# A change to a kernel

A Trainium2 kernel in Tile. Each change is traced through the code before it is run; then its result is given, and at the end why.

## The inputs

From the reference program:

~~~python
D_MODEL = 1024
BATCH = 1
SEQ = 128
DEPTH = 1
DEC_BATCH = 1
DEC_SEQ = 1024
PAST_LEN = 128
GRID_W = 64
N_DIR = 2
RWKV_HEADS = 8
RWKV_HEAD_DIM = 64
RWKV_WIDTH = RWKV_HEADS * RWKV_HEAD_DIM
DECAY_LORA = 64
ICLR_LORA = 64
GATE_LORA = 128
MLSTM_HEADS = 4
MLSTM_HEAD_DIM = 128
MLSTM_WIDTH = MLSTM_HEADS * MLSTM_HEAD_DIM
MLSTM_CHUNK = 64
D_FF = 2816
RMS_EPS = 1e-6
RWKV_GN_EPS = 64e-5
MLSTM_GN_EPS = 1e-5
DECAY_SCALE = 0.606531
RWKV_COLS = 3 * RWKV_WIDTH + N_DIR * DECAY_LORA + N_DIR * ICLR_LORA + GATE_LORA
MLSTM_COLS = 4 * MLSTM_WIDTH + 2 * N_DIR * MLSTM_HEADS
GATE_COLS = 2 * D_MODEL
IN_COLS = RWKV_COLS + MLSTM_COLS + GATE_COLS
kernel_name = 'bidir_rwkv7_mlstm_prefix_dit_step'
_first_inputs = setup_inputs
_narrow_inputs = setup_inputs
~~~

The reference program's inputs, by name, type and shape:

~~~text
x_prompt: float32 [1, 128, 1024]
x_sample: float32 [1, 1024, 1024]
c: float32 [1, 1024]
state_rwkv: float32 [1, 1, 2, 8, 64, 64]
state_mlstm_C: float32 [1, 1, 2, 4, 128, 128]
state_mlstm_n: float32 [1, 1, 2, 4, 128]
state_mlstm_m: float32 [1, 1, 2, 4]
c_ctx: float32 [1024]
ada_w: float32 [1, 1024, 6144]
ada_b: float32 [1, 6144]
norm_g: float32 [1, 4, 1024]
w_in: float32 [1, 1024, 6032]
rwkv_mu: float32 [1, 1920]
rwkv_w0: float32 [1, 2, 512]
rwkv_w_up: float32 [1, 2, 64, 512]
rwkv_a0: float32 [1, 2, 512]
rwkv_a_up: float32 [1, 2, 64, 512]
rwkv_g_up: float32 [1, 128, 512]
rwkv_kk_scale: float32 [1, 512]
rwkv_k_a: float32 [1, 512]
rwkv_r_k: float32 [1, 8, 64]
rwkv_lnx_g: float32 [1, 512]
rwkv_lnx_b: float32 [1, 512]
mlstm_conv: float32 [1, 3, 3, 1024]
mlstm_gate_b: float32 [1, 2, 2, 4]
mlstm_gn_g: float32 [1, 512]
w_branch_rwkv: float32 [1, 512, 1024]
w_branch_mlstm: float32 [1, 512, 1024]
w_out: float32 [1, 1024, 1024]
ffn_up: float32 [1, 1024, 5632]
ffn_conv: float32 [1, 3, 3, 2816]
ffn_conv_b: float32 [1, 2816]
ffn_down: float32 [1, 2816, 1024]
~~~

## The kernel

This version passes the check below. Parts that the changes do not touch are left out, as marked.

~~~python
from contextlib import ExitStack
import numpy as np
import concourse.bass as bass
import concourse.tile as tile
from concourse import mybir
F32 = mybir.dt.float32
F32R = mybir.dt.float32r
AF = mybir.ActivationFunctionType
ALU = mybir.AluOpType
PSUM = bass.MemoryType.PSUM
DRAM = bass.MemoryType.DRAM
T = 1152
NB = 9
G3 = 384
D = 1024
LC = 64
# ... lines 17 to 30 left out
        for j in (-1, 0, 1):
            if i == 0 and j == 0:
                continue
            wt = w(3 * (i + 1) + j + 1)
            r0, r1 = max(0, -i), min(16, 16 - i)
            c0, c1 = max(0, -j), min(64, 64 - j)
            o = out[:, r0:r1, c0:c1]
            v.scalar_tensor_tensor(o, img[:, r0 + i:r1 + i, c0 + j:c1 + j], wt, o, op0=ALU.mult, op1=ALU.add)
            if i == 0:
                o = acc[:, max(0, -j):128 - max(0, j)]
                v.scalar_tensor_tensor(o, raw[:, max(0, j):128 - max(0, -j)], wt, o, op0=ALU.mult, op1=ALU.add)
def tile_kernel(tc, A, O, dbg=None, stop=None):
    with ExitStack() as ctx:
# ... lines 44 to 54 stand in the diff
            return dbg[name]
# ... lines 56 to 70 stand in the diff
    pst = [ExitStack()]
    def banks(**kw):
        pst[0].close()
        pst[0] = ExitStack()
        for nm, n in kw.items():
            rings[nm] = pst[0].enter_context(tc.tile_pool(name=nm, bufs=n, space=PSUM))
    def psg(shape, name="pg"):
        return rings["pg"].tile(shape, F32, tag="pg", name=name)
    def pss(shape, name="ps"):
        return rings["ps"].tile(shape, F32, tag="ps", name=name)
    def psf(shape, name="pf"):
        return rings["pf"].tile(shape, F32, tag="pf", name=name)
    ctx.callback(lambda: pst[0].close())
    banks(pg=3, ps=5)
    def xrows(b):
        return A["x_prompt"][0] if b == 0 else A["x_sample"][0][128 * (b - 1):128 * b]
# ... lines 87 to 92 left out
    bond = dram("bond", [4, 128, T])
    sgdd = dram("sgdd", [128, T])
    yrd = dram("yrd", [4, 128, T])
    qkd = dram("qkd", [NB, 128, 8, 128])
    vmd = dram("vmd", [NB, 128, 4, 128])
    sod = dram("sod", [NB, 128, 4, 128])
    gtd = dram("gtd", [16, T])
    red = dram("red", [2, 36, 2])
    mpd = dram("mpd", [2, 4, NB])
# ... lines 102 to 105 left out
    x1d = dram("x1d", [NB, 128, D])
    wp = pool("wp", 2)
    zsc = ExitStack()
    zst = [pool("zst", 3, zsc)]
    st0 = ExitStack()
    awp = pool("awp", 3, st0)
    xp = pool("xin", 1, st0)
    crp = pool("crp", 1, st0)
    cr = crp.tile([128, 8, 2], F32, name="cr")
    dma(cr[:, :, 0], A["c_ctx"].rearrange("(p k) -> p k", k=8))
    dma(cr[:, :, 1], A["c"][0].rearrange("(p k) -> p k", k=8))
    xts = []
    def load_x(b):
        xt = xp.tile([128, D], F32, name="xt", tag="xt", bufs=NB)
        dma(xt, xrows(b))
        xts.append(xt)
    ident = cst.tile([128, 128], F32, name="ident")
    gp.memset(ident, 0.0)
    gp.affine_select(ident, ident, pattern=[[-1, 128]], compare_op=ALU.not_equal, fill=1.0, base=0,
                     channel_multiplier=1)
    sel = cst.tile([128, 2], F32, name="sel")
    gp.memset(sel, 0.0)
    for j in range(4):
        gp.affine_select(sel, sel, pattern=[[-1, 2]], compare_op=ALU.not_equal, fill=1.0, base=-32 * j,
                         channel_multiplier=1)
    eps6 = cst.tile([128, 1], F32, name="eps6")
    gp.memset(eps6, 1e-6)
    mhalf = cst.tile([128, 8], F32, name="mhalf")
    gp.memset(mhalf, -0.5)
    par = cst.tile([128, 512], F32, name="par")
    off = {}
    prow = pool("prow", 1, st0)
    def load_params(b0, b1, dma_, row):
        rows = {b: row[:, 128 * (b - b0):128 * (b - b0) + 128] for b in range(b0, b1)}
        gp.memset(row[:, 0:128 * (b1 - b0)], 0.0)
        pos = 0
        for item in PARAM_ROWS:
            if item is None:
# ... lines 144 to 146 left out
            ap = A[nm]
# ... lines 148 to 159 left out
        for b in range(b0, b1):
            pt = psg([128, 128], "ptpar")
            pe.transpose(pt, rows[b], ident)
            v.tensor_copy(par[:, 128 * b:128 * b + 128], pt)
    load_params(0, 1, pdma, prow.tile([128, 128], F32, name="prow"))
# ... lines 165 to 168 left out
    gp.memset(ones, 1.0)
    blk = cst.tile([128, 128], F32, name="blk")
    gp.memset(blk, 0.0)
    gp.memset(blk[0:64, 0:64], 1.0)
    gp.memset(blk[64:128, 64:128], 1.0)
    msk = cst.tile([128, 2, 128], F32, name="msk")
    gp.memset(msk, 1.0)
    for h in range(2):
        r = slice(64 * h, 64 * h + 64)
        for d in range(2):
            for inc in range(2):
                sgn = 1 if d == 0 else -1
                gp.affine_select(msk[r, d, 64 * inc:64 * inc + 64], msk[r, d, 64 * inc:64 * inc + 64],
                                 pattern=[[sgn, 64]], compare_op=ALU.is_ge, fill=0.0,
# ... lines 183 to 188 left out
    wa = A["ada_w"][0].rearrange("(p k) n -> p k n", k=8)
    def mod_cols(c0, n, na, aw_, rowpool, ps_):
        rows = []
        for c in range(c0, c0 + n, 512):
# ... lines 193 to 203 left out
            rows.append(row)
        nb = n // 128
        pt = ps_([128, nb, 2], "pmt")
# ... lines 207 to 209 left out
        v.tensor_tensor(modT[:, b0:b0 + nb, :], pt,
                        P("ada_b", b0, nb).unsqueeze(2).to_broadcast([128, nb, 2]), op=ALU.add)
    def ng(i):
        return P("norm_g", 8 * i, 8).unsqueeze(2).to_broadcast([128, 8, 2])
# ... lines 214 to 219 left out
    wa2 = A["ada_w"][0][:, 0:2 * D].rearrange("(p k) (a n) -> p k a n", k=8, a=2)
    def mods1(f):
        aw = awp.tile([128, 8, 2, 128], F32, name="aw")
        dma(aw, wa2[:, :, :, 128 * f:128 * f + 128])
        pm = pss([128, 256], "pmod")
# ... lines 225 to 231 left out
    def mods1b(f, row):
        pt = pss([128, 2, 2], "pmt")
        for j in range(2):
            pe.matmul(pt[:, j, :], row[:, 128 * j:128 * j + 128], sel, start=True, stop=True)
        v.tensor_tensor(modT[:, f:f + 9:8, :], pt, par[:, off["ada_b"] + f:off["ada_b"] + f + 9:8].unsqueeze(2)
                        .to_broadcast([128, 2, 2]), op=ALU.add)
        v.scalar_tensor_tensor(sc1[:, f, :], modT[:, 8 + f, :], 1.0, P("norm_g", f).to_broadcast([128, 2]),
                               op0=ALU.add, op1=ALU.mult)
    def rstd_of(src, dst, eps, n):
        s.activation(dst, src, AF.Sqrt, bias=eps[:src.shape[0]], scale=1.0 / n)
        v.reciprocal(dst, dst)
    ssx = crp.tile([128, NB], F32, name="ssx")
    def norm_x(g):
        g3 = slice(3 * g, 3 * g + 3)
        for b in range(3 * g, 3 * g + 3):
            sq = xp.tile([128, D], F32, name="sq", tag="sq", bufs=2)
            if g == 1:
                v.scalar_tensor_tensor(sq, xts[b], 1.0, xts[b], op0=ALU.mult, op1=ALU.mult,
                                       accum_out=ssx[:, b:b + 1])
# ... lines 251 to 255 left out
    def mod_x(g, fs=range(8)):
        for f in fs:
# ... lines 258 to 263 left out
            for a, b, c in ((0, 1, 0), (1, 3, 1)) if g == 0 else ((0, 3, 1),):
# ... lines 265 to 267 left out
                else:
                    s.activation(hf[:, a:b], pt[:, a:b], AF.Identity, scale=sc1[:, f, c:c + 1],
                                 bias=sh1[:, f, c:c + 1])
# ... lines 271 to 305 left out
        pt = (ps_ or psg)([128, G3])
# ... lines 307 to 363 left out
        for (w2, _), pt in zip(first, pts):
# ... lines 365 to 367 left out
    for (_, ev), pt in zip(first, pts):
# ... lines 369 to 408 left out
    def solve(r, d, e, spare=None):
# ... lines 410 to 416 left out
        X = Xf.rearrange("n (i c) -> n i c", c=32)
# ... lines 418 to 445 left out
    def zm_o(f):
        so = stage()
# ... lines 448 to 451 left out
    def zm_v(f):
# ... lines 453 to 457 left out
        for q in range(3):
            pt = pss([128, 3, 128], "ptvm")
            for j in range(3):
                b = 3 * q + j
                pe.transpose(pt[:, j, :], vf[:, 128 * b:128 * b + 128], ident)
            s.activation(vs[:, G3 * q:G3 * q + G3], pt.rearrange("p a b -> p (a b)"), AF.Copy)
        adma(vmd[:, :, f, :].rearrange("b p t -> p b t"), vs.rearrange("p (b t) -> p b t", t=128))
    def zm_qk(f):
# ... lines 466 to 473 left out
        adma(qkd[:, :, f, :].rearrange("b p t -> p b t"), acc.rearrange("p (b t) -> p b t", t=128))
    def wl_pos(d, g):
        if d == 0:
            return [(slice(6 * g, 6 * g + 6), slice(0, 6), None)]
        if g == 0:
            return [(slice(0, 2), slice(0, 2), -1), (slice(14, 18), slice(2, 6), -1)]
        return [(slice(14 - 6 * g + 0, 20 - 6 * g), slice(0, 6), -1)]
    FILL = [[(zm_o, 0), (zm_qk, 0), (zm_gates, 0), (zm_qk, 1)],
# ... lines 482 to 485 left out
    for p in range(4):
        pc = slice(128 * p, 128 * p + 128)
        wraw = stage()[:, 0:512]
        wup = [pp.tile([128, 4, 128], F32R, name=f"wup{i}", tag=f"wup{i}") for i in range(2)]
        for i, nm in enumerate(("rwkv_w_up", "rwkv_a_up")):
            for h in range(2):
                dma(wraw[64 * h:64 * h + 64, 256 * i:256 * i + 256].rearrange("r (d c) -> r d c", d=2),
                    A[nm][0][:, :, pc].rearrange("d r c -> r d c"))
# ... lines 494 to 503 left out
        sq = pp.tile([128, T], F32, name="sqk", tag="zmisc")
        s.activation(sq, kt, AF.Square, scale=P("rwkv_kk_scale", p))
        for g in range(3):
            gs = slice(G3 * g, G3 * g + G3)
            pt = pss([128, G3], "ptss")
            pe.matmul(pt, blk, sq[:, gs], start=True, stop=True)
# ... lines 510 to 515 left out
        for d in range(2):
# ... lines 517 to 519 left out
            for g in range(3):
                gs = slice(G3 * g, G3 * g + G3)
                pt = pss([128, G3], "ptw")
                for i in range(2):
                    pe.matmul(pt, wup[i][:, d], twd[d][:, gs], start=(i == 0), stop=(i == 1))
                s.activation(cs_[:, gs], pt, AF.Sigmoid, bias=P("rwkv_w0", 4 * d + p))
                pt = pss([128, G3], "pta")
                for i in range(2):
                    pe.matmul(pt, wup[i][:, 2 + d], zad[d][:, gs], start=(i == 0), stop=(i == 1))
                s.activation(at_[:, gs], pt, AF.Sigmoid, bias=P("rwkv_a0", 4 * d + p))
            for g in range(3):
                gs = slice(G3 * g, G3 * g + G3)
                cg = slice(6 * g, 6 * g + 6)
# ... lines 533 to 545 left out
                for n, c, st in wl_pos(d, g):
                    v.tensor_copy(WL[:, n, d, p:p + 1] if st is None else WL[:, n, d, p:p + 1][:, ::st],
# ... lines 548 to 567 left out
                pt = pss([128, 6, LC], "ptA")
                for c in range(6):
                    for h in range(2):
                        hr = slice(64 * h, 64 * h + 64)
                        pe.matmul(pt[hr, c, :], BK[hr, c, 0, :], KR[hr, c, 0, :], start=True, stop=True)
# ... lines 573 to 580 left out
            elif p > 0:
                solve(p - 1, d, gp)
            if d == 0:
                fill = iter(FILL[p])
                fn, f = next(fill)
                fn(f)
        vst = pp.tile([128, NB, 128], F32, name="vst", tag="zmisc")
        for q in range(3):
            pt = pss([128, 3, 128], "ptv")
            for j in range(3):
                b = 3 * q + j
                pe.transpose(pt[:, j, :], vt[:, 128 * b:128 * b + 128], ident)
            s.activation(vst[:, 3 * q:3 * q + 3, :], pt, AF.Copy)
        for h in range(2):
            adma(Vd[h, :, p].rearrange("(b t) c -> t b c", t=128), vst[:, :, 64 * h:64 * h + 64])
        v.scalar_tensor_tensor(kds, rt, P("rwkv_r_k", p), kds, op0=ALU.mult, op1=ALU.mult)
        for g in range(3):
            gs = slice(G3 * g, G3 * g + G3)
            pt = pss([128, G3], "ptbn")
            pe.matmul(pt, blk, kds[:, gs], start=True, stop=True)
            v.tensor_tensor(vt[:, gs], pt, vt[:, gs], op=ALU.mult)
        dma(bond[p], vt)
        for fn, f in fill:
            fn(f)
    stp.close()
    if stop in ("prep", "sol"):
        return
    def zg_groups(fs):
# ... lines 609 to 611 left out
        for i, f in enumerate(fs):
# ... lines 613 to 615 left out
            for g in range(3):
# ... lines 617 to 624 left out
                s.activation(sg[:, G3 * g:G3 * g + G3], pt, AF.Tanh, scale=0.5)
                if g == 2:
                    adma(sgz[f], sg)
                yield
    def fill(n):
        for _ in range(n):
            next(zq, None)
    banks(pg=2, ps=3, pf=3)
    zsc.close()
    zst[0] = pool("zst2", 2, zsc)
    mpc = ExitStack()
    yhp = pool("yh", 1, mpc)
    ysum = yhp.tile([128, NCH, 4, 64], F32, name="ysum", tag="yh")
# ... lines 638 to 646 stand in the diff
        for i in range(2):
# ... lines 648 to 654 stand in the diff
    def new_suv(n):
        suv = cp.tile([128, 2, 2, 2, 4, LC], F32, name="suv", tag="suv", bufs=2)
        for d in range(2):
            c = ORDER[n][d]
            for h in range(2):
                r = slice(64, 128) if h == 0 else slice(0, 64)
                src = Vd[h, c * LC:c * LC + LC].rearrange("t p n -> t (p n)")
# ... lines 662 to 681 stand in the diff
        c = ORDER[n][d]
        q = Front()
        q.KA = cp.tile([128, 4, 2, 128], F32, name="KA", tag="KA", bufs=4)
        for h in range(2):
            hr = slice(64 * h, 64 * h + 64)
            dma(q.KA[hr, :, h, :], KRd[d, c, :, hr].rearrange("p k n -> k p n"))
        q.BK = cp.tile([128, 4, 128], F32, name="BKs", tag="BKs")
        dma(q.BK, BKd[d, c].rearrange("p k n -> k p n"))
        q.TT = TTs[d][n % 2]
        q.AB = ABs[d][n % 2]
        q.XN = cp.tile([128, 4, 32], F32, name="XN", tag="XN", bufs=4)
        xt = Xtd[d].rearrange("(p c h b) (s t) -> p c h b s t", c=NCH, h=2, b=2, s=32)
        xn = Xnd[d].rearrange("(p c h b) (s t) -> p c h b s t", c=NCH, h=2, b=2, s=32)
        f0 = 32 * d
        for h in range(2):
# ... lines 697 to 699 left out
            pdma(q.XN[64 * h + f0:64 * h + f0 + 32], xn[:, c, h, d].rearrange("p s t -> s p t"))
        return q
    def scores(n, d, q):
        f0 = 32 * d
        f1 = 32 - f0
        sc_ = [psf([128, 4, 128], f"psc{h}") for h in range(2)]
        for p, h, hr in HP:
            pe.matmul(sc_[h][:, p, :], q.BK[hr, p, :], q.KA[hr, p, h, :], start=True, stop=True)
        pt = psf([128, 4, 128], "pbk")
        for p in range(4):
            pe.transpose(pt[:, p, :], q.BK[:, p, :], ident)
        q.A0 = cp.tile([128, 4, 32], F32, name="A0", tag="A0")
        for h in range(2):
            hr = slice(64 * h, 64 * h + 64)
            orr = slice(64 - 64 * h, 128 - 64 * h)
            a0 = 64 * h + f0
            s.activation(q.A0[a0:a0 + 32], sc_[h][a0:a0 + 32, :, f1:f1 + 32], AF.Copy)
            v.tensor_tensor(q.KA[orr, :, h, :], sc_[h][orr], msk[orr, d:d + 1, :].to_broadcast([64, 4, 128]),
                            op=ALU.mult)
            v.tensor_tensor(q.AB[hr, :, h, :], sc_[h][hr, :, 64:128],
                            msk[hr, d:d + 1, 64:128].to_broadcast([64, 4, 64]), op=ALU.mult)
        q.BT = cp.tile([128, 4, 128], F32, name="BT", tag="BT", bufs=3)
        s.activation(q.BT, pt, AF.Copy)
    def merge(qs):
        HT = cp.tile([128, 4, 32], F32, name="HT", tag="HT")
        pt = psf([128, 4, 32], "pmh")
# ... lines 726 to 732 left out
        pt = psf([128, 4, 32], "pmt")
# ... lines 734 to 745 left out
    def back(n, qs, suv, suv_next, parts):
        pt = pss([128, 2, 4, LC], "pP")
        for d, q in enumerate(qs):
            for p, h, hr in HP:
                pe.matmul(pt[hr, d, p, :], q.KA[:, p, h, 0:64], suv[:, d, h, 0, p, :], start=True, stop=True)
        Pm = cp.tile([128, 2, 4, LC], F32, name="Pm", tag="Pm", bufs=1)
        s.activation(Pm, pt, AF.Copy, scale=-1.0)
        next(parts)
        pt = pss([128, 2, 4, LC], "pU")
        for d, q in enumerate(qs):
            for p, h, hr in HP:
                pe.matmul(pt[hr, d, p, :], q.TT[:, p, h, :], Pm[:, d, p, :], start=True, stop=True)
        v.tensor_copy(suv[0:64, :, 0, 1], pt[0:64])
        s.activation(suv[64:128, :, 1, 1], pt[64:128], AF.Copy)
        next(parts)
        pn = pss([128, 2, 4, LC], "pN")
        for d, q in enumerate(qs):
            for p, h, hr in HP:
                pe.matmul(pn[hr, d, p, :], q.BT[:, p, 64 * h:64 * h + 64], suv[:, d, h, 1, p, :],
                          start=True, stop=True)
        sn = cp.tile([128, 2, 4, LC], F32, name="sn", tag="sn2", bufs=1)
        for h in range(2):
            hr = slice(64 * h, 64 * h + 64)
            v.tensor_tensor(sn[hr], pn[hr], suv[hr, :, h, 0], op=ALU.add)
            wl = WL[hr, n].unsqueeze(3).to_broadcast([64, 2, 4, LC])
            v.tensor_tensor(sn[hr] if suv_next is None else suv_next[hr, :, h, 0], sn[hr], wl, op=ALU.mult)
        py = pss([128, 2, 4, LC], "pY")
        for d, q in enumerate(qs):
            for p, h, hr in HP:
                pe.matmul(py[hr, d, p, :], q.KA[:, p, h, 64:128], suv[:, d, h, 0, p, :], start=True, stop=False)
                pe.matmul(py[hr, d, p, :], q.AB[:, p, h, :], suv[:, d, h, 1, p, :], start=False, stop=True)
        for d in range(2):
            c = ORDER[n][d]
            if c not in seen:
                s.activation(ysum[:, c], py[:, d], AF.Copy)
                seen.add(c)
            else:
                v.tensor_tensor(ysum[:, c], py[:, d], ysum[:, c], op=ALU.add)
# ... lines 784 to 796 stand in the diff
        bs = slice(128 * b, 128 * b + 128)
# ... lines 798 to 816 stand in the diff
            for p in range(4):
                for h in range(2):
                    hr = slice(64 * h, 64 * h + 64)
                    pe.matmul(pt[hr, p, 64 * c:64 * c + 64], y[hr, 4 * c + p, :], ident[hr, hr],
                              start=True, stop=True)
        yt = rp.tile([128, 4, 128], F32, name="yt", tag="yt")
        for p in range(4):
            s.activation(yt[:, p, :], pt[:, p, :], AF.Identity, scale=P("rwkv_lnx_g", p), bias=P("rwkv_lnx_b", p))
        gp.tensor_tensor(yt, yt, bon, op=ALU.add)
        pgg = psf([128, 4, 128], "pgg")
# ... lines 827 to 835 stand in the diff
        gp.memset(gi, 0.0)
        gp.memset(gf, 0.0)
        for d in range(2):
            for t_, o in ((gi, 0), (gf, 8)):
                dma(t_[64 * d:64 * d + 36], gtd[o + 4 * d:o + 4 * d + 4].rearrange("h (c t) -> (h c) t", t=128))
        yield
        bb = mg.tile([128, 128], F32, name="bb")
        v.scalar_tensor_tensor(bb, gf, -1.0, gf, op0=ALU.mult, op1=ALU.max)
        s.activation(bb, bb, AF.Exp, scale=-1.0)
        s.activation(bb, bb, AF.Ln, bias=ones[:, 0:1])
        lf = gf
        v.scalar_tensor_tensor(lf, gf, 0.0, bb, op0=ALU.min, op1=ALU.subtract)
        gg = gi
        GG = mg.tile([128, 128], F32, name="GG")
        bG = mg.tile([128, 2], F32, name="bG")
        for d in range(2):
            r = slice(64 * d, 64 * d + 64)
# ... lines 853 to 862 left out
        for d in range(2):
            rr = mg.tile([4, NB, 2], F32, name=f"rr{d}")
            dma(rr, red[d].rearrange("(h c) x -> h c x", c=NB))
            rrs.append(rr)
            m0 = mg.tile([4, 1], F32, name=f"m0{d}")
            dma(m0, A["state_mlstm_m"][0, 0, d].unsqueeze(1))
            m0s.append(m0)
        yield
        for d, (rr, m0) in enumerate(zip(rrs, m0s)):
            mm = mg.tile([4, NB + 2], F32, name=f"mm{d}")
            mpv = mg.tile([4, NB], F32, name=f"mpv{d}")
            v.tensor_scalar(mm[:, 0:1], rr[:, 0, 1:2], 0.0, rr[:, 0, 0:1], op0=ALU.max, op1=ALU.add)
            dma(O["s_m"][0, 0, d].unsqueeze(1), mm[:, 0:1])
            gp.memset(mpv[:, 0:1], 0.0)
# ... lines 877 to 885 left out
        mc = mg.tile([128, 1], F32, name="mc")
        gp.memset(mc, 0.0)
        for d in range(2):
            dma(mc[64 * d:64 * d + 36], mpd[d].rearrange("h c -> (h c)").unsqueeze(1))
        yield
        mx = mg.tile([128, 1], F32, name="mx")
# ... lines 892 to 898 left out
        mcs = mg.tile([128, 1], F32, name="mcs")
        v.tensor_scalar(mcs, mc, LSC, None, op0=ALU.add)
        it = lf
        s.activation(it, Ms, AF.Exp, scale=-1.0, bias=mcs)
        dc = mg.tile([128, 1], F32, name="dc")
        v.tensor_tensor(dc, mc, mx, op=ALU.subtract)
        s.activation(dc, dc, AF.Exp)
        for d in range(2):
            r = slice(64 * d, 64 * d + 36)
            dma(Mrd[0, d], Ms[r])
            dma(Mrd[1, d], it[r])
            dma(dcd[d].unsqueeze(1), dc[r])
        yield
        for i, (t_, o) in enumerate(zip((gg, em, gg), gT)):
            pt = psf([128, 128], "pgt")
            pe.transpose(pt, t_, ident)
            if i == 0:
                v.tensor_scalar(o, pt, LSC, None, op0=ALU.add)
                v.tensor_scalar(gg, gg, mx, None, op0=ALU.subtract)
                s.activation(gg, gg, AF.Exp)
            else:
                v.tensor_copy(o, pt)
        dma(decb, dcd.rearrange("d r -> (d r)").unsqueeze(0).to_broadcast([128, 72]))
        yield
# ... lines 923 to 977 stand in the diff
    mp = pool("ms", 2, mpc)
    mf = pool("mf", 2, mpc)
    mbig = mf.tile([128, 2, 128], F32, name="mbig", bufs=1)
    gp.memset(mbig, 0.0)
    for d in range(2):
        sgn = 1 if d == 0 else -1
        gp.affine_select(mbig[:, d], mbig[:, d], pattern=[[sgn, 128]], compare_op=ALU.is_ge, fill=BIG,
                         base=0, channel_multiplier=-sgn)
    if stop == "yr":
# ... lines 987 to 994 stand in the diff
        return t_[:, 64 * d:64 * d + 36].rearrange("p (h c) -> p h c", c=NB)[:, :, c]
    class Chunk:
        pass
    def mload(d, c):
        q = Chunk()
        q.d, q.c = d, c
        q.qk = mp.tile([128, 8, 128], F32, name="qk", tag="qk", bufs=3)
        dma(q.qk, qkd[c])
        q.MI = mp.tile([128, 2, 4, 128], F32, name="MI", tag="MI", bufs=4)
        for x in range(2):
            src = Mrd[x, d].rearrange("(h c) t -> h c t", c=NB)[:, c, :]
            dma(q.MI[:, x], src.unsqueeze(0).to_broadcast([128, 4, 128]))
        return q
# ... lines 1008 to 1014 stand in the diff
        for h in range(4):
            s.activation(dm[:, h, :], dm[:, h, :], AF.Exp, scale=-1.0, bias=cols(gT[0], d, c)[:, h:h + 1])
        if c not in Ss:
            pp_ = psf([128, 4, 128], "pmP")
            for h in range(4):
                pe.matmul(pp_[:, h, :], q.qk[:, 4 + h, :], q.qk[:, h, :], start=True, stop=True)
            Ss[c] = mp.tile([128, 4, 128], F32, name="S", tag="S", bufs=8)
            s.activation(Ss[c], pp_, AF.Copy)
        pk = psf([128, 4, 128], "pmk")
        for h in range(4):
            pe.transpose(pk[:, h, :], q.qk[:, 4 + h, :], ident)
        q.kw = mp.tile([128, 4, 128], F32, name="kw", tag="kw", bufs=2)
# ... lines 1027 to 1029 left out
        gp.tensor_tensor(qi, q.qk[:, 0:4, :], qi, op=ALU.mult)
    def mback(q, CN):
        d, c = q.d, q.c
        CN2 = mp.tile([128, 4, 130], F32, name="CN", tag=f"CN{d}")
        gp.tensor_tensor(CN2[:, :, 0:129], CN[:, :, 0:129],
                         decb[:, 36 * d:36 * d + 36].rearrange("p (h c) -> p h c", c=NB)[:, :, c]
                         .unsqueeze(2).to_broadcast([128, 4, 129]), op=ALU.mult)
        pn = pair("pmN")
        for h in range(4):
            o = pn[:, h // 2, h % 2, 0:129]
            pe.matmul(o, q.MI[:, 0, h, :], q.vx[:, h, 0:129], start=True, stop=False)
            pe.matmul(o, q.MI[:, 1, h, :], CN[:, h, 0:129], start=False, stop=True)
        pc = pair("pmC")
        for h in range(4):
            pe.matmul(pc[:, h // 2, h % 2, 0:129], q.kw[:, h, :], q.vx[:, h, 0:129], start=True, stop=True)
        den = mp.tile([128, 2, 2], F32, name="den", tag="den")
        dn = pn[:, :, :, 128]
# ... lines 1047 to 1067 stand in the diff
        sq = mf.tile([128, 4, 128], F32, name="sqm", tag="sqm")
        va = mf.tile([128, 4], F32, name="va", tag="va")
        for h in range(4):
            s.activation(sq[:, h, :], h3[:, h, :], AF.Square, bias=mu[:, h:h + 1], accum_out=va[:, h:h + 1])
        v.tensor_scalar(va, va, 1.0 / 128, 1e-5, op0=ALU.mult, op1=ALU.add)
        gp.tensor_tensor(va, va, mhalf[:, 0:4], op=ALU.pow)
        for h in range(4):
            v.tensor_scalar(h3[:, h, :], h3[:, h, :], mu[:, h:h + 1], va[:, h:h + 1], op0=ALU.add, op1=ALU.mult)
        so = mf.tile([128, 4, 128], F32, name="som", tag="sqm")
        dma(so, sod[c])
        yield
        pt = psf([128, 4, 128], "pmf")
        for h in range(4):
            pe.transpose(pt[:, h, :], h3[:, h, :], ident)
        for h in range(4):
            v.scalar_tensor_tensor(so[:, h, :], pt[:, h, :], P("mlstm_gn_g", h), so[:, h, :],
# ... lines 1084 to 1134 stand in the diff
        del fins[0:1]
        for m in half:
            next(m)
        if i + 2 < len(SEQ):
            mfront(qs[i + 2])
        fill(1)
# ... lines 1141 to 1154 stand in the diff
        mpc.close()
        return
    mpc.close()
    zsc.close()
    zst[0] = pool("zst3", 3, zsc)
    with tc.tile_pool(name="br", bufs=1) as bp, tc.tile_pool(name="brl", bufs=2) as bl:
        ys = [bp.tile([128, 2, 4, T], F32R, name="y2" + nm) for nm in "mr"][::-1]
        def load_y(y2, src, dma_):
            for k in range(4):
                yt = stage()
                dma_(yt, src[k])
                s.activation(y2[:, 0, k], yt, AF.Copy)
                v.tensor_tensor(y2[:, 1, k], yt, y2[:, 0, k].bitcast(F32), op=ALU.subtract)
        load_y(ys[0], yrd, pdma)
        fill(80)
        load_y(ys[1], ymd, dma)
        banks(pg=5, ps=3)
        wb = (A["w_branch_rwkv"][0], A["w_branch_mlstm"][0])
        for f in range(8):
            w2 = split_w([kp(w[:, 128 * f:128 * f + 128]) for w in wb], 8, 128)
            mod_cols(128 * (16 + 3 * f), 384, 128,
                     lambda: stage()[:, 0:D].rearrange("p (k n) -> p k n", k=8), bl, pss)
            sgs = []
            for i in range(2):
                t_ = bl.tile([128, T], F32, name=f"sg{i}", tag="sg", bufs=3)
                dma(t_, sgz[8 * i + f])
                sgs.append(t_)
            for g in range(3):
                gs = slice(G3 * g, G3 * g + G3)
# ... lines 1184 to 1188 left out
                gp.tensor_tensor(m, m, sgs[1][:, gs], op=ALU.add)
# ... lines 1190 to 1192 left out
    zsc.close()
# ... lines 1194 to 1201 left out
    def modulate(pool, xh, b, scale, shift, AS):
        g, o = divmod(b, 3)
        c = 0 if b == 0 else 1
        for q in range(2):
            pt = pss([128, 4, 128], "ptx")
            for j in range(4):
                f = 4 * q + j
                pe.transpose(pt[:, j, :], xh[:, 128 * f:128 * f + 128], ident)
            hf = pool.tile([128, 4, 128], F32, name="hf", tag="hf")
            for j in range(4):
                f = 4 * q + j
                if b == NB - 1 and j % 2:
                    s.activation(hf[:, j, :], pt[:, j, :], AF.Identity, scale=scale[:, f, c:c + 1],
                                 bias=shift[:, f, c:c + 1])
# ... lines 1216 to 1221 left out
            (v if b == NB - 1 else gp).tensor_tensor(lo, hf, hi.bitcast(F32), op=ALU.subtract)
    def bcast_rows(row, pool, src):
        rows = []
        for c in range(2):
            dst = row(c)
            dg = pool.tile([128, 2, 4, 128], F32, name="dg", tag="wlo", bufs=4)
            for q in range(2):
                pt = psg([128, 4, 128], "pbc")
                v.tensor_tensor(dg[:, q], ident.unsqueeze(1).to_broadcast([128, 4, 128]),
                                src[:, 4 * q:4 * q + 4, c:c + 1].to_broadcast([128, 4, 128]), op=ALU.mult)
                pe.matmul(pt, ones, dg[:, q], start=True, stop=True)
                v.tensor_copy(dst[:, 512 * q:512 * q + 512], pt.rearrange("p a b -> p (a b)"))
            rows.append(dst)
        return rows
    with tc.tile_pool(name="wo", bufs=1) as wop, tc.tile_pool(name="wot", bufs=2) as wt:
        gr = None
        wo2 = [split_w([A["w_out"][0][128 * k:128 * k + 128].unsqueeze(1)], 1, D, wop, f"wo{k}", 1) for k in range(8)]
# ... lines 1239 to 1247 left out
        for blocks in ((0, 1),) + tuple((b,) for b in range(2, NB)):
            pts = {b: [psg([128, 512], "pwo") for q in range(2)] for b in blocks}
            wo_mm(pts, blocks)
            if gr is None:
                gr = bcast_rows(lambda c: wop.tile([128, D], F32, name=f"grow{c}"), wp, g1)
            for b in blocks:
# ... lines 1254 to 1258 left out
                for q in range(2):
                    pt = pts[b][q]
                    s.activation(ob[:, 512 * q:512 * q + 512], pt, AF.Square, accum_out=ss[:, q:q + 1])
# ... lines 1262 to 1268 left out
                s.activation(ob, xt, AF.Square, accum_out=s2)
# ... lines 1270 to 1278 left out
    up, down = A["ffn_up"][0], A["ffn_down"][0]
    NG = 2
    with tc.tile_pool(name="fa", bufs=1) as fa:
        acc = fa.tile([128, NB, D], F32, name="facc")
        with tc.tile_pool(name="ff", bufs=NG + 1) as fp, tc.tile_pool(name="fc", bufs=1) as fc, \
                tc.tile_pool(name="wd", bufs=NG + 1) as wdp:
            uas = {}
            def up_act(i):
                raw = fc.tile([128, T], F32, name="uraw", tag="uraw")
                ua = fc.tile([128, T], F32, name="ua", tag="ua")
                def evac(g, pt):
                    gs = slice(G3 * g, G3 * g + G3)
                    s.activation(raw[:, gs], pt, AF.Copy)
                    s.activation(ua[:, gs], pt, AF.Identity, scale=P("ffn_conv", 22 * 4 + i),
                                 bias=P("ffn_conv_b", i))
# ... lines 1294 to 1297 left out
            def up_val(i):
                ua = uas.pop(i)
                f2 = fp.tile([128, 2, T], F32R, name="f2", tag="f2")
                def evac(g, pt):
                    gs = slice(G3 * g, G3 * g + G3)
# ... lines 1303 to 1307 left out
            def out_norm(b):
                sq = fc.tile([128, D], F32, name="sq3", tag="uraw")
                ss = fa.tile([128, 2], F32, name="ss3", tag="ss3", bufs=3)
                for q in range(2):
                    qs = slice(512 * q, 512 * q + 512)
                    s.activation(sq[:, qs], acc[:, b, qs], AF.Square, accum_out=ss[:, q:q + 1])
                v.tensor_scalar(ss[:, 0:1], ss[:, 0:1], 1.0 / D, 1e-6, op0=ALU.mult, op1=ALU.add)
                s.activation(ss[:, 1:2], ss[:, 1:2], AF.Sqrt, bias=ss[:, 0:1], scale=1.0 / D)
                v.reciprocal(ss[:, 1:2], ss[:, 1:2])
                return ss[:, 1:2]
            def out_sum(b, rs):
                x, y = x3[b // 3][:, b % 3, :], x3[b // 3][:, 3 + b % 3, :]
                out = O["y_prompt"][0] if b == 0 else O["y_sample"][0][128 * (b - 1):128 * b]
                for q in range(2):
                    qs = slice(512 * q, 512 * q + 512)
                    v.scalar_tensor_tensor(x[:, qs], y[:, qs], rs, x[:, qs], op0=ALU.mult, op1=ALU.add)
                    if b == NB - 1:
                        dma(out[:, qs], x[:, qs])
                if b < NB - 1:
# ... lines 1327 to 1329 left out
            for g0 in range(0, NFB, NG):
                fs, wds = [], []
                for i in range(g0, g0 + NG):
                    fs.append(up_val(i))
                    wds.append(split_w([down[128 * i:128 * i + 128].unsqueeze(1)], 1, D, wdp, "wd", NG + 1))
# ... lines 1335 to 1347 left out
                for b in range(NB):
                    bs = slice(128 * b, 128 * b + 128)
# ... lines 1350 to 1371 left out
_OUTS = [("y_prompt", (1, 128, 1024)), ("y_sample", (1, 1024, 1024)), ("s_rwkv", (1, 1, 2, 8, 64, 64)),
         ("s_C", (1, 1, 2, 4, 128, 128)), ("s_n", (1, 1, 2, 4, 128)), ("s_m", (1, 1, 2, 4))]
def kernel(**inputs):
# ... lines 1375 to 1377 left out
    arrays, A = {}, {}
    for name in _INS:
        a = np.ascontiguousarray(inputs[name])
        arrays[f"in_{name}"] = a
        A[name] = nc.dram_tensor(f"in_{name}", a.shape, mybir.dt.from_np(a.dtype), kind="ExternalInput").ap()
    O = {n: nc.dram_tensor(n, sh, F32, kind="ExternalOutput").ap() for n, sh in _OUTS}
# ... lines 1384 to 1387 left out
~~~

## The check

Each version is built for the chip and then run in the instruction-level simulator with its race detector on. The run must end, and the outputs must be finite and agree with the reference within bounds. A version can fail by a data race, a semaphore race, a deadlock, NaN or inf, wrong values, a read of memory that it has not written, or a refusal by the build. The simulator fills memory that was never written with NaN and refuses most reads of bytes that still belong to an earlier tile. Tile gives a tile its slot at its first write; tiles of one tag take their slots in the order in which the code first writes them, while other ready work may be reordered; a deadlock over slots is found when the kernel is built. The race detector takes semaphore waits and drains, with what follows from them, as order. Queue order serves between TensorE's matmuls and transposes, except in the row-tile case below; on another engine it does not order a compute instruction's write after an earlier compute instruction's read, whatever the distance. It also counts as data races, when nothing orders them, two engines on one PSUM bank and 32-partition quadrant, reads included; two matmuls from different row tiles of one tiling mode into one bank and quadrant; and two Pool instructions in which different Q7 cores both read or both write the same 16 partitions, the cores being counted from each operand's start partition. A wait on an engine's compute instruction covers its earlier compute instructions. Most reads of SBUF or PSUM bytes last written under another tensor's name are refused, padding included.

## Change 1, to the kernel above

~~~diff
--- before.py
+++ after.py
@@ -44,11 +44,23 @@
         _body(tc, ctx, A, O, dbg or {}, stop)
 def _body(tc, ctx, A, O, dbg, stop):
     nc = tc.nc
-    v, s, gp = nc.vector, nc.scalar, nc.gpsimd
-    dma = nc.sync.dma_start
-    pdma = nc.gpsimd.dma_start
-    adma = nc.scalar.dma_start
-    wdma = nc.scalar.dma_start
+    class Ordered:
+        def __init__(self, eng):
+            self.eng, self.on = eng, False
+        def __getattr__(self, name):
+            f = getattr(self.eng, name)
+            def call(*a, **k):
+                i = f(*a, **k)
+                return tc.keep_in_program_order(i) if self.on else i
+            return call
+    v, s, gp, pe, sy = (Ordered(e) for e in (nc.vector, nc.scalar, nc.gpsimd, nc.tensor, nc.sync))
+    dma, pdma, adma, wdma = sy.dma_start, gp.dma_start, s.dma_start, s.dma_start
+    def pinned(it):
+        for e in (v, s, gp, sy):
+            e.on = True
+        next(it)
+        for e in (v, s, gp, sy):
+            e.on = False
     dpool = ctx.enter_context(tc.tile_pool(name="dram", bufs=1, space=DRAM))
     def dram(name, shape):
         if name in dbg:
@@ -56,15 +68,6 @@
         return dpool.tile(list(shape), F32, name=name)
     def pool(name, bufs, stack=None):
         return (stack or ctx).enter_context(tc.tile_pool(name=name, bufs=bufs))
-    class Ordered:
-        on = False
-        def matmul(self, *a, **k):
-            return self.keep(nc.tensor.matmul(*a, **k))
-        def transpose(self, *a, **k):
-            return self.keep(nc.tensor.transpose(*a, **k))
-        def keep(self, i):
-            return tc.keep_in_program_order(i) if self.on else i
-    pe = Ordered()
     cst = pool("cst", 1)
     actp = pool("actp", 1)
     rings = {}
@@ -638,9 +641,9 @@
     mk = pool("mk", 1, mpc)
     gT = [mk.tile([128, 128], F32, name=f"gT{i}") for i in range(3)]
     decb = mk.tile([128, 72], F32, name="decb")
-    rpc = ExitStack()
-    rp = pool("rpost", 1, rpc)
-    ysp = pool("ysp", 1, rpc)
+    rp = pool("rpost", 1, mpc)
+    cpc = ExitStack()
+    ysp = pool("ysp", 1, cpc)
     TTs = [[ysp.tile([128, 4, 2, LC], F32, name=f"TT{d}{i}") for i in range(2)] for d in range(2)]
     ABs = [[ysp.tile([128, 4, 2, LC], F32, name=f"AB{d}{i}") for i in range(2)] for d in range(2)]
     for d in range(2):
@@ -648,7 +651,7 @@
             v.memset(TTs[d][i], 0.0)
             for h in range(2):
                 gp.memset(ABs[d][i][64 - 64 * h:128 - 64 * h, :, h, :], 0.0)
-    cp = pool("scan", 2, rpc)
+    cp = pool("scan", 2, cpc)
     seen = set()
     ORDER = [(0, 1), (1, 0)] + [(2 + i, 17 - i) for i in range(16)]
     HP = [(p, h, slice(64 * h, 64 * h + 64)) for p in range(4) for h in range(2)]
@@ -662,20 +665,23 @@
                 pdma(suv[r, d, h].rearrange("t x p n -> t x (p n)"),
                      src.unsqueeze(1).to_broadcast([64, 2, 4 * LC]))
         return suv
-    def init_state(latent, suv):
-        if not latent:
+    def state_load():
+        st = rp.tile([128, 2, 4, 64], F32, name="st0", tag="yt")
+        for d in range(2):
+            dma(st[:, d], A["state_rwkv"][0, 0, d].rearrange("(p h) i j -> (h i) p j", h=2))
+        return st
+    def init_state(st, suv):
+        if st is None:
             for h in range(2):
                 gp.memset(suv[64 * h:64 * h + 64, :, h, 0], 0.0)
             return
+        pt = pss([128, 2, 4, 64], "pst")
         for d in range(2):
-            st = cp.tile([128, 4, 64], F32, name="st0", tag="sn2", bufs=1)
-            dma(st, A["state_rwkv"][0, 0, d].rearrange("(p h) i j -> (h i) p j", h=2))
-            pt = pss([128, 4, 64], "pst")
             for p, h, hr in HP:
-                pe.matmul(pt[hr, p, :], st[hr, p, :], ident[hr, hr], start=True, stop=True)
-            for h in range(2):
-                hr = slice(64 * h, 64 * h + 64)
-                v.tensor_copy(suv[hr, d, h, 0], pt[hr])
+                pe.matmul(pt[hr, d, p, :], st[hr, d, p, :], ident[hr, hr], start=True, stop=True)
+        for h in range(2):
+            hr = slice(64 * h, 64 * h + 64)
+            v.tensor_copy(suv[hr, :, h, 0], pt[hr])
     class Front:
         pass
     def loads(n, d):
@@ -784,13 +790,14 @@
         next(parts)
         return sn
     def finish_ctx(sn):
+        pt = pss([128, 2, 4, 64], "pfs")
         for d in range(2):
-            pt = pss([128, 4, 64], "pfs")
             for p, h, hr in HP:
-                pe.matmul(pt[hr, p, :], sn[hr, d, p, :], ident[hr, hr], start=True, stop=True)
-            so = cp.tile([128, 4, 64], F32, name="so", tag="sn2", bufs=1)
-            v.tensor_copy(so, pt)
-            dma(O["s_rwkv"][0, 0, d].rearrange("(p h) i j -> (h i) p j", h=2), so)
+                pe.matmul(pt[hr, d, p, :], sn[hr, d, p, :], ident[hr, hr], start=True, stop=True)
+        so = rp.tile([128, 2, 4, 64], F32, name="so", tag="yt")
+        v.tensor_copy(so, pt)
+        for d in range(2):
+            dma(O["s_rwkv"][0, 0, d].rearrange("(p h) i j -> (h i) p j", h=2), so[:, d])
     gup = rp.tile([128, 512], F32, name="gup", bufs=1)
     dma(gup, A["rwkv_g_up"][0])
     def rpost(b):
@@ -798,19 +805,19 @@
         y = ysum[:, 2 * b:2 * b + 2].rearrange("t c p n -> t (c p) n")
         sgd = rp.tile([128, 128], F32, name="sgd2", tag="sgd2", bufs=2)
         dma(sgd, sgdd[:, bs])
-        bon = rp.tile([128, 4, 128], F32, name="bon", tag="bon")
-        dma(bon, bond[:, :, bs].rearrange("p c t -> c p t"))
         mu = rp.tile([128, 8], F32, name="ymu", tag="ymu", bufs=2)
         v.tensor_reduce(mu, y, axis=mybir.AxisListType.X, op=ALU.add)
         v.tensor_scalar(mu, mu, -1.0 / 64, None, op0=ALU.mult)
-        sq = rp.tile([128, 64], F32, name="sqy", tag="sqy")
+        v.tensor_tensor(y, y, mu.unsqueeze(2).to_broadcast([128, 8, 64]), op=ALU.add)
+        sq = rp.tile([128, 8, 64], F32, name="sqy", tag="bon")
+        s.activation(sq, y, AF.Square)
         va = rp.tile([128, 8], F32, name="yva", tag="yva", bufs=2)
-        for i in range(8):
-            s.activation(sq, y[:, i], AF.Square, bias=mu[:, i:i + 1], accum_out=va[:, i:i + 1])
+        v.tensor_reduce(va, sq, axis=mybir.AxisListType.X, op=ALU.add)
         v.tensor_scalar(va, va, 1.0 / 64, 64e-5, op0=ALU.mult, op1=ALU.add)
         gp.tensor_tensor(va, va, mhalf, op=ALU.pow)
-        for i in range(8):
-            v.tensor_scalar(y[:, i], y[:, i], mu[:, i:i + 1], va[:, i:i + 1], op0=ALU.add, op1=ALU.mult)
+        v.tensor_tensor(y, y, va.unsqueeze(2).to_broadcast([128, 8, 64]), op=ALU.mult)
+        bon = rp.tile([128, 4, 128], F32, name="bon", tag="bon")
+        pdma(bon, bond[:, :, bs].rearrange("p c t -> c p t"))
         yield
         pt = psf([128, 4, 128], "pgt")
         for c in range(2):
@@ -827,9 +834,9 @@
         for p in range(4):
             pe.matmul(pgg[:, p, :], gup[:, 128 * p:128 * p + 128], sgd, start=True, stop=True)
         v.tensor_tensor(yt, pgg, yt, op=ALU.mult)
-        dma(yrd[:, :, bs].rearrange("p c t -> c p t"), yt)
+        pdma(yrd[:, :, bs].rearrange("p c t -> c p t"), yt)
         yield
-    mg = pool("mg", 1, rpc)
+    mg = pool("mg", 1, cpc)
     def gates():
         gi = mg.tile([128, 128], F32, name="gi")
         gf = mg.tile([128, 128], F32, name="gf")
@@ -923,55 +930,52 @@
     def between(n):
         if n + 1 == len(ORDER):
             for i in range(3):
-                if i == 1 and posts:
-                    next(posts.pop())
+                if due:
+                    due.pop(0)()
                 fill(2)
                 yield
             return
         qs = fr[n + 1]
         for d in range(2):
             scores(n + 1, d, qs[d])
-            if d == 1 and posts:
-                next(posts.pop())
             yield
         m = merge(qs)
         next(m)
+        if due:
+            due.pop(0)()
         fill(2)
         next(m)
         yield
     POST = {1: 0, 11: 4, 12: 5, 13: 3, 14: 6, 15: 2, 16: 7}
     zq = zg_groups(list(range(NZ0, 16)))
+    st0 = state_load()
     fr = {n: [loads(n, d) for d in range(2)] for n in range(2)}
     for d in range(2):
         scores(0, d, fr[0][d])
     for _ in merge(fr[0]):
         pass
     suv = new_suv(0)
-    init_state(False, suv)
-    gate = gates()
-    posts = []
+    init_state(None, suv)
+    gate, posts, due = gates(), [], []
     pe.on = True
     for n in range(len(ORDER)):
-        nxt = None if n in (1, len(ORDER) - 1) else new_suv(n + 1)
+        nxt = None if n + 1 == len(ORDER) else new_suv(n + 1)
+        if n == 1:
+            init_state(st0, nxt)
         if n > 0 and n + 1 < len(ORDER):
             fr[n + 1] = [loads(n + 1, d) for d in range(2)]
-        sn = back(n, fr.pop(n), suv, nxt, between(n))
+        sn = back(n, fr.pop(n), suv, None if n == 1 else nxt, between(n))
+        suv = nxt
         if n == 1:
-            finish_ctx(sn)
-            nxt = new_suv(n + 1)
-            init_state(True, nxt)
-        suv = nxt
-        if 2 < n < 9:
-            next(gate)
+            due.append(lambda sn=sn: finish_ctx(sn))
+        due += [lambda r=r: next(r) for r in posts]
+        posts = []
         if n in POST:
             posts.append(rpost(POST[n]))
-            next(posts[-1])
-    for b in (1, 8):
-        r = rpost(b)
-        next(r)
-        fill(2)
-        next(r)
-    rpc.close()
+            next(posts[0])
+        if 2 < n < 9:
+            pinned(gate)
+    cpc.close()
     if stop == "scan":
         mpc.close()
         return
@@ -987,8 +991,15 @@
         mpc.close()
         return
     banks(pg=2, ps=2, pf=2)
-    hsum = yhp.tile([128, NB, 4, 128], F32, name="hsum", tag="yh")
+    h0 = mp.tile([128, 4, 128], F32, name="h0", tag="h0", bufs=1)
+    hsum = []
     seen, Ss = set(), {}
+    def hs_of(c):
+        if c == 0:
+            return h0
+        if not hsum:
+            hsum.append(yhp.tile([128, NB - 1, 4, 128], F32, name="hsum", tag="yh"))
+        return hsum[0][:, c - 1]
     def pair(name):
         return pss([128, 2, 512], name)[:, :, 0:260].rearrange("p q (j n) -> p q j n", n=130)
     def cols(t_, d, c):
@@ -1008,7 +1019,7 @@
     def mfront(q):
         d, c = q.d, q.c
         dm, qi = q.MI[:, 0], q.MI[:, 1]
-        q.vx = mp.tile([128, 4, 130], F32, name="vx", tag="vx", bufs=3)
+        q.vx = mp.tile([128, 4, 130], F32, name="vx", tag="vx", bufs=2)
         dma(q.vx[:, :, 0:128], vmd[c])
         gp.memset(q.vx[:, :, 128:129], 1.0)
         gp.tensor_tensor(dm, dm, mbig[:, d:d + 1, :].to_broadcast([128, 4, 128]), op=ALU.add)
@@ -1047,21 +1058,22 @@
         v.tensor_tensor(den, dn, cols(gT[1], d, c).rearrange("p (q j) -> p q j", j=2), op=ALU.max)
         v.scalar_tensor_tensor(den, dn, -1.0, den, op0=ALU.mult, op1=ALU.max)
         v.reciprocal(den, den)
-        hs = hsum[:, c].rearrange("p (q j) n -> p q j n", j=2)
+        hs = hs_of(c).rearrange("p (q j) n -> p q j n", j=2)
         if c not in seen:
             for h in range(4):
                 s.activation(hs[:, h // 2, h % 2, :], pn[:, h // 2, h % 2, 0:128], AF.Copy,
                              scale=den[:, h // 2, h % 2:h % 2 + 1])
             seen.add(c)
         else:
-            ht = mp.tile([128, 2, 2, 128], F32, name="ht", tag="ht", bufs=1)
-            v.tensor_tensor(ht, pn[:, :, :, 0:128], den.unsqueeze(3).to_broadcast([128, 2, 2, 128]), op=ALU.mult)
-            gp.tensor_tensor(hs, hs, ht, op=ALU.add)
+            for h in range(4):
+                o = hs[:, h // 2, h % 2, :]
+                v.scalar_tensor_tensor(o, pn[:, h // 2, h % 2, 0:128], den[:, h // 2, h % 2:h % 2 + 1], o,
+                                       op0=ALU.mult, op1=ALU.add)
         C4 = CN2.rearrange("p (q j) n -> p q j n", j=2)[:, :, :, 0:129]
         v.tensor_tensor(C4, pc[:, :, :, 0:129], C4, op=ALU.add)
         return CN2
     def mfinish(c):
-        h3 = hsum[:, c]
+        h3 = hs_of(c)
         mu = mf.tile([128, 4], F32, name="mu", tag="mu")
         v.tensor_reduce(mu, h3, axis=mybir.AxisListType.X, op=ALU.add)
         v.tensor_scalar(mu, mu, -1.0 / 128, None, op0=ALU.mult)
@@ -1084,51 +1096,57 @@
                                    op0=ALU.mult, op1=ALU.mult)
         dma(ymd[:, :, 128 * c:128 * c + 128].rearrange("h p t -> p h t"), so)
         yield
-    def state(latent):
-        CNs = []
-        for d in range(2):
-            CN = mp.tile([128, 4, 130], F32, name="CN", tag=f"CN{d}")
-            if not latent:
-                gp.memset(CN, 0.0)
-            else:
-                cn = mf.tile([128, 4, 128], F32, name="cn0", tag="sqm")
-                dma(cn, A["state_mlstm_C"][0, 0, d].rearrange("h v k -> v h k"))
-                nr = mf.tile([4, 128], F32, name="nr0", tag="nr0")
-                dma(nr, A["state_mlstm_n"][0, 0, d])
-                pt = psf([128, 4, 128], "pmi")
-                for h in range(4):
-                    pe.transpose(pt[:, h, :], cn[:, h, :], ident)
-                v.tensor_copy(CN[:, :, 0:128], pt)
-                pt = psf([128, 4], "pmi2")
-                pe.transpose(pt, nr, ident[0:4, 0:4])
-                v.tensor_copy(CN[:, :, 128], pt)
-            CNs.append(CN)
-        return CNs
-    def states_out(CNs):
-        for d in range(2):
-            pt = psf([128, 4, 128], "pmo")
-            for h in range(4):
-                pe.transpose(pt[:, h, :], CNs[d][:, h, 0:128], ident)
-            co = mf.tile([128, 4, 128], F32, name="co", tag="sqm")
-            v.tensor_copy(co, pt)
-            dma(O["s_C"][0, 0, d].rearrange("h v k -> v h k"), co)
-            pt = psf([4, 128], "pmo2")
-            pe.transpose(pt, CNs[d][:, :, 128], ident)
-            no = mf.tile([4, 128], F32, name="no", tag="nr0")
-            v.tensor_copy(no, pt)
-            dma(O["s_n"][0, 0, d], no)
+    def state(d, cn=None, nr=None):
+        CN = mp.tile([128, 4, 130], F32, name="CN", tag=f"CN{d}")
+        if cn is None:
+            gp.memset(CN, 0.0)
+            return CN
+        pt = psf([128, 4, 128], "pmi")
+        for h in range(4):
+            pe.transpose(pt[:, h, :], cn[:, h, :], ident)
+        v.tensor_copy(CN[:, :, 0:128], pt)
+        pt = psf([128, 4], "pmi2")
+        pe.transpose(pt, nr, ident[0:4, 0:4])
+        v.tensor_copy(CN[:, :, 128], pt)
+        return CN
+    def state_loads(d):
+        cn = mf.tile([128, 4, 128], F32, name="cn0", tag="sqm")
+        dma(cn, A["state_mlstm_C"][0, 0, d].rearrange("h v k -> v h k"))
+        nr = mf.tile([4, 128], F32, name="nr0", tag="nr0")
+        dma(nr, A["state_mlstm_n"][0, 0, d])
+        return cn, nr
+    def state_out(d, CN):
+        pt = psf([128, 4, 128], "pmo")
+        for h in range(4):
+            pe.transpose(pt[:, h, :], CN[:, h, 0:128], ident)
+        co = mf.tile([128, 4, 128], F32, name="co", tag="sqm")
+        v.tensor_copy(co, pt)
+        dma(O["s_C"][0, 0, d].rearrange("h v k -> v h k"), co)
+        pt = psf([4, 128], "pmo2")
+        pe.transpose(pt, CN[:, :, 128], ident)
+        no = mf.tile([4, 128], F32, name="no", tag="nr0")
+        v.tensor_copy(no, pt)
+        dma(O["s_n"][0, 0, d], no)
     MORD = [(0, 0)] + [(1 + i, 8 - i) for i in range(8)]
     SEQ = [(d, cc[d]) for cc in MORD for d in range(2)]
-    CNs = state(False)
+    CNs = [state(d) for d in range(2)]
     qs = [mload(*dc) for dc in SEQ[0:3]]
+    sts = [state_loads(d) for d in range(2)]
+    rps = [rpost(b) for b in (1, 8)]
+    next(rps[0])
     for q in qs[0:2]:
         mfront(q)
+    next(rps[1])
+    fill(2)
     fins, half = [], []
     for i, (d, c) in enumerate(SEQ):
         if i + 3 < len(SEQ):
             qs.append(mload(*SEQ[i + 3]))
         done = c in seen
         CNs[d] = mback(qs[i], CNs[d])
+        if i < 2:
+            next(rps[i])
+            sts[d] = state(d, *sts[d])
         for m in half:
             next(m)
         half = fins[0:1]
@@ -1141,14 +1159,14 @@
         if done:
             fins.append(mfinish(c))
         if i == 1:
-            states_out(CNs)
-            CNs = state(True)
-            fill(2)
+            for e in range(2):
+                state_out(e, CNs[e])
+            CNs = sts
     for m in half:
         next(m)
     for m in fins:
         next(m)
-        fill(4)
+        fill(2)
         next(m)
     pe.on = False
     if stop == "ym":
~~~

### Trace

1. The diff, hunk by hunk.
 - Engine wrappers: `Ordered` now covers v, s, gp, pe and sy, and `pinned` switches four of them on for one `next`.
 - Pools: `rp` moves to `mpc`. `ysp`, `cp` and `mg` go to `cpc`.
 - `state_load`/`init_state`: one `st0` tile [128,2,4,64], tag "yt", and one PSUM tile "pst".
 - `finish_ctx`: one PSUM tile "pfs", and `so` under tag "yt".
 - `rpost`: in-place centring, `sq` under tag "bon", a later `bon`, and DMAs moved to the Pool queue.
 - `between` and the scan loop: `posts.pop()` gives way to a `due` list. The tail for blocks 1 and 8 moves into the mLSTM loop.
 - mLSTM: `h0` apart from `hsum`, `vx` with 2 buffers, `ht` gone, and `state`/`state_out` per direction.

2. Wrappers. `__getattr__` forwards every call, and with `on` False returns the instruction unchanged. `pe.on = True` precedes the scan, as before. The dropped `keep` method has no other caller in the printed lines. `pinned(gate)` runs for n = 3..8, six times, matching the six `next(gate)` of the condition `2 < n < 9`. This closes.

3. Does tag "yt" (one buffer) get its tiles in a usable order? `st0` is written before the loop and read by `init_state(st0, nxt)` at n = 1. `so` is written by `finish_ctx` in `between(2)`, and the `yt` of block 0 comes later. Each tile's readers are issued before the next tile's first write, so the tag closes.

4. Does `finish_ctx` come too late for `sn`? `sn` has tag "sn2" with `bufs=1`. The `sn` of n = 1 is read in the third `next(parts)` of `back(2)`, while `back(2)` writes its own `sn` before that. So the write at n = 2 waits for PE matmuls issued later. Those matmuls follow pN, pY and the first half of `merge`, on a PE kept in program order. pY reads `KA`, `AB` and `suv`; `merge` reads n = 3 fronts; none reads the `sn` of n = 2. PSUM tag "ps" has 3 slots: pN is held, pY takes pP's slot, and pfs can take pU's. The vector engine is not pinned at n = 2, so its other work can go ahead. No cycle forms, and the wait resolves.

5. `init_state` at n = 1 fills the `nxt` that n = 2 uses, with `back(1, ..., None, ...)` writing its state into `sn`. The suv of n = 2 takes the slot of n = 0, whose readers are done in program order. pst is [128,2,4,64] fp32 = 2048 bytes per partition, one bank. Each matmul covers its own 64 columns with start and stop. This closes.

6. `rpost` arithmetic. The old code computed sum((y+mu)^2) and then (y+mu)*va; the new code adds mu in place, squares, reduces, scales. The values are the same. Tag "bon": `sq` is 8·64·4 = 2048 bytes, the same as `bon`. At n = 12, `sq` of block 5 waits for `bon` of block 4, which the second stage reads at n = 13. PE work of `back(13)` needs nothing from block 5, so this is a delay and no cycle.

7. Does every generator get both of its `next` calls? `rpost` yields once after the statistics and once after `pdma(yrd[:, :, bs]..., yt)`. The write of yrd is therefore in the second stage only.
 The loop order after `back(n)` is `due += [... for r in posts]`, `posts = []`, then, for n in POST, append and run the first stage.
 - n = 1: due = [finish_ctx], posts = [block 0].
 - n = 2: `between(2)` pops finish_ctx; afterwards due = [block 0].
 - n = 3: `between(3)` pops block 0.
 So a second stage runs two steps after its post.
 - n = 11: posts = [block 4]. n = 12: due = [block 4], posts = [block 5]. n = 13 pops block 4.
 - n = 14 pops 5, n = 15 pops 3, n = 16 pops 6.

8. The last trips. After `back(15)`, due = [block 6] and posts = [block 2]. `between(16)` pops block 6; afterwards due = [block 2] and posts = [block 7], whose first stage runs. `between(17)` takes the branch `n + 1 == len(ORDER)` (18) and may pop three entries, but due holds only block 2. After `back(17)`, `due += ...` makes due = [block 7]; the loop ends there. In the earlier version `posts.pop()` at i == 1 of `between(17)` ran block 7 directly.

9. Does a later line drain `due`? After the loop come `cpc.close()`, the mLSTM setup, and `rps = [rpost(b) for b in (1, 8)]`. The mLSTM loop calls `next(rps[i])`, `state`, `half`, `fins`, `mfront` and `fill`; no printed line calls `due.pop` or `next(posts...)`. `rps` covers blocks 1 and 8 only. So block 7's second stage never runs.

10. Consequence. The columns yrd[:, :, 896:1024] have no writer: the only printed write to yrd is in `rpost`, and blocks 0, 4, 5, 3, 6, 2, 1, 8 cover the others. `load_y(ys[0], yrd, pdma)` issues `dma_(yt, src[k])` over all T = 1152 columns for k = 0..3. It reads 128 columns of DRAM that were never written, which the simulator fills with NaN. The ACT copy and the vector subtract would carry them into the branch matmuls.

11. Remaining mLSTM places. SEQ[0] and SEQ[1] are both c = 0, so they use `h0`. `hsum` under tag "yh" is first written at i = 2, after both `next(rps[i])` have read `ysum`; the slot order holds. `sqm` has two buffers for the two `cn0` tiles, read by `state` at i = 0 and 1 before `co` is written. `nr0` likewise. CN{d}: initial, mback's, then the latent one, which needs the initial one free, and mback has read that. The accumulation `scalar_tensor_tensor` takes pn as its only PSUM tensor input (den is a pointer scalar), and the Trainium skill's PSUM page allows a VectorE instruction one such input. The growth from `rp` staying open is a few tiles of 2 KiB or less, against `ht`, one `vx` and part of `hsum` saved. No fault shows here.

12. Weighing. The waits of steps 4 and 6 resolve. The lost second stage of block 7 holds on every schedule, since it comes from the Python loop itself. It is met when `load_y` reads yrd after the mLSTM phase, as a read of bytes never written; NaN in the outputs would be the later symptom of the same fault. The forecast is a failure by that read.

Verdict before the run: it reads memory that it has not written, or goes out of bounds (chance of passing: 4 in 100).

### Result

The version produced NaN or inf.

~~~text
NonfiniteError: yrd_77 has 16384 nan elements, 11.11111111111111%
~~~

## Trying a fix

Steps 7 to 10 found this. The message's `yrd_77` is `yrd` as one `src[k]` slice: 16384 = 128·128 of 128·1152 elements, one of nine blocks, 11.11 percent. The repair must run block 7's closure in `due` before `cpc.close()`, ahead of blocks 1 and 8.

~~~diff
--- before.py
+++ after.py
@@ -976,4 +976,6 @@
         if 2 < n < 9:
             pinned(gate)
+    while due:
+        due.pop(0)()
     cpc.close()
     if stop == "scan":
~~~

After `back(17)` the list holds only block 7, so the drain issues its two "pf" tiles and its `pdma` into columns 896:1024; all nine blocks then have a writer. Its `bon` and `yt` are used before block 1 takes those tags, and the drain comes before `banks(pg=2, ps=2, pf=2)`. It adds no tile size. The risk left is a race after the mLSTM phase, or a wrong value, that the NaN hid. Chance of passing: 85 in 100.

The patched version passed the check.

The pass confirms that the lost second stage of block 7 was the fault; the patched version was not run on a chip. The patch cures it, but issues that stage after `back(17)`, not between its parts. "must run block 7's closure in `due` before `cpc.close()`" is too strong: `rp` is in `mpc`, so a drain after it but before `next(rps[0])` supplies the writer too. A drain just before `load_y` would come too late: the stage reads `ysum`, whose slot `hsum` takes at i = 2, and block 1 takes the one buffer of `bon` before that. Queueing block 7 before `back(17)` would keep the interleaving.

## Why change 1 failed

The rule that decides the case is Python's own: a generator issues what lies after its first `yield` only when `next` is called again, and a closure left in a list issues nothing. The NaN fill of unwritten memory, a rule of the check, turns the missing store into the message. The kernel before change 1 was protected by `next(posts.pop())` at `i == 1`. A chip would be harmed (not run): those columns have no writer, so stale DRAM would enter the branch matmuls.

The trace in hindsight. The cause was right; the kind of failure was not. Steps 7 to 9 decided it and hold: they carry `due` and `posts` to n = 17 and find no later drain. Step 12 and the verdict are false in the kind, "a failure by that read": the check reported NaN in `yrd` itself, neither as a refused read of unwritten memory nor as the NaN in the outputs that step 12 put as "the later symptom". Step 11 is false in "part of `hsum` saved": `hsum` shares tag "yh" with `ysum`, whose 18 chunks of 1024 bytes keep that slot at 18432 bytes, so only `ht` and one `vx` are saved and `h0` adds 2 KiB. The failing version reached the simulator, so the build found no deadlock over slots, which bears out that the waits of steps 4 and 6 resolve; the patched version keeps the printed lines of steps 4, 6 and 11 and passed. Left-out lines, such as those of `merge`, lie behind step 4.

To carry over. When deferred work moves into a queue drained inside a fixed loop, follow the last entry queued by the loop and check that a drain still follows it; a delay of two steps overruns a loop that leaves room for one.
